# A change to a kernel

A Trainium2 kernel in raw Bass for eight cores. Each change is traced through the code before it is run; then its result is given, and at the end why.

## The inputs

From the reference program:

~~~python
D_MODEL = 1024
BATCH = 1
SEQ = 1024
DEPTH = 2
CHUNK = 64
N_EVEN = (DEPTH + 1) // 2
N_ODD = DEPTH // 2
D_FF = 4 * D_MODEL
RMS_EPS = 1e-6
RET_WIDTH = D_MODEL // 2
RET_HEADS = 4
RET_HEAD_DIM = RET_WIDTH // RET_HEADS
RET_ROPE_BASE = 10000.0
GN_EPS = 1e-5
POOL_WIDTH = D_MODEL - RET_WIDTH
POOL_WINDOWS = (2, 4, 8, 16)
POOL_GROUPS = len(POOL_WINDOWS)
POOL_GROUP_DIM = POOL_WIDTH // POOL_GROUPS
AB_IN_WIDTH = 4 * RET_WIDTH + POOL_WIDTH
AB_OUT_WIDTH = RET_WIDTH + POOL_WIDTH
ATT_HEADS = 16
ATT_HEAD_DIM = D_MODEL // ATT_HEADS
LEFT_CHUNKS = 8
BAND = (LEFT_CHUNKS + 1) * CHUNK
REL_CLIP = 128
N_REL = 2 * REL_CLIP + 1
NEG_INF = -1e30
kernel_name = "hybrid_retention_pool_chunkattn_trunk"
_drawn_inputs = setup_inputs
def setup_inputs(seed: int = 0) -> dict:
    key = jax.random.key(seed)
    ks = jax.random.split(key, 16)
    f32 = jnp.float32
    def nrm(k, shape, scale):
        return jax.random.normal(k, shape, f32) * scale
    return {
        "x": nrm(ks[0], (BATCH, SEQ, D_MODEL), 1.0),
        "mix_norm": 1.0 + nrm(ks[1], (DEPTH, D_MODEL), 0.05),
        "ffn_norm": 1.0 + nrm(ks[2], (DEPTH, D_MODEL), 0.05),
        "w_ffn_in": nrm(ks[3], (DEPTH, D_MODEL, D_FF), D_MODEL ** -0.5),
        "w_ffn_out": nrm(ks[4], (DEPTH, D_FF, D_MODEL), D_FF ** -0.5),
        "ab_w_in": nrm(ks[5], (N_EVEN, D_MODEL, AB_IN_WIDTH), D_MODEL ** -0.5),
        "ab_gn_gain": 1.0 + nrm(ks[6], (N_EVEN, RET_WIDTH), 0.05),
        "ab_w_pool": nrm(ks[7], (N_EVEN, POOL_GROUPS, POOL_GROUP_DIM, POOL_GROUP_DIM), POOL_GROUP_DIM ** -0.5),
        "ab_pool_scale": 1.0 + nrm(ks[8], (N_EVEN, POOL_WIDTH), 0.1),
        "ab_w_out": nrm(ks[9], (N_EVEN, AB_OUT_WIDTH, D_MODEL), AB_OUT_WIDTH ** -0.5),
        "c_w_qkv": nrm(ks[10], (N_ODD, D_MODEL, 3 * D_MODEL), D_MODEL ** -0.5),
        "c_rel_bias": nrm(ks[11], (N_ODD, ATT_HEADS, N_REL), 0.5),
        "c_w_out": nrm(ks[12], (N_ODD, D_MODEL, D_MODEL), D_MODEL ** -0.5),
        "final_norm": 1.0 + nrm(ks[13], (D_MODEL,), 0.05),
    }
def setup_inputs(seed=0):
    import zlib
    import numpy as np
    out = dict(_drawn_inputs(seed))
    spreads = {}
    factors = {'ab_gn_gain': 2.897, 'c_rel_bias': 2.669}
    for name, (base, spread) in spreads.items():
        noise = np.random.default_rng([zlib.crc32(name.encode()), seed]).standard_normal(out[name].shape)
        drawn = base * np.exp(spread * noise) if base else spread * noise
        out[name] = __import__('jax').numpy.asarray(drawn.astype(out[name].dtype))
    for name, factor in factors.items():
        out[name] = (out[name] * factor).astype(out[name].dtype)
    return out
~~~

## The kernel

This version passes the check below. Parts that the changes do not touch are left out, as marked.

~~~python
from contextlib import ExitStack
import concourse.bass as bass
from concourse import mybir
CORES = 8
P = 128
D = 1024
S = 1024
KT = D // P
OWN = S // CORES
CHUNK = 64
BACK = 8 * CHUNK
WIN = BACK + OWN
PRE = S - WIN
WB, PB = WIN // P, PRE // P
HW = WIN // 2
BANK = 512
# ... lines 17 to 19 left out
HALO = max(POOL_WINDOWS)
EDGE = max(POOL_WINDOWS)
FB = 4
PAIRS = 8
DH = 64
# ... lines 25 to 33 left out
KB = PB + WB - 1
# ... lines 35 to 38 left out
U_MLP0 = U_OUT0 + KT
# ... lines 40 to 44 left out
U_BACK1 = U_IN1 + KT * FB
N_UNITS = U_BACK1 + KT * FB
# ... lines 47 to 50 left out
PARTS = ((0, BANK), (BANK, BANK // 2), (BANK + BANK // 2, BANK // 2))
# ... lines 52 to 54 left out
IN1 = [(j, p) for js in ((0, 1), *((j,) for j in range(2, 2 * FB))) for ps in ((0, 1), (2, 3)) for j in js for p in ps]
IN1_END = [max(n for n, (i, _) in enumerate(IN1) if i == j) for j in range(2 * FB)]
HIDDEN_TURN, HIDDEN_HI = 4, 5
C_K0 = 0
# ... lines 59 to 75 stand in the diff
T_GN = T_ID + P
T_PS = T_GN + RET_HEADS
T_CNT = T_PS + GROUPS
T_KD = T_CNT + GROUPS * WB * EDGE
# ... lines 80 to 85 left out
class Chain:
    def __init__(self, eng, sem):
        self.eng, self.sem, self.k = eng, sem, 0
    def link(self, ins):
        ins.then_inc(self.sem, 1)
        self.k += 1
        self.eng.wait_ge(self.sem, self.k)
# ... lines 93 to 96 left out
def places(first, more, skip_up=False):
# ... lines 98 to 110 left out
        place, before, times = free.pop(0)
# ... lines 112 to 120 left out
def halves(x):
    return x.rearrange("p (c n) -> p c n", c=2)
def trunk(nc, weights, x_in, gains_in, small, rot, decay, w_pool, bias_in, gain_in, out):
    with ExitStack() as ctx:
        def sb(name, shape, dt=F32):
            return ctx.enter_context(nc.sbuf_tensor(name, shape, dt))
        def sem(name):
            return ctx.enter_context(nc.semaphore(name))
# ... lines 129 to 133 left out
        X = sb("X", [P, KT, WIN])
        g_at = place()
        G_hi = sb("G_hi", [P, KT, HALO + WIN], F32R)
        G_lo = sb("G_lo", [P, KT, HALO + WIN], F32R)
        a_at = place()
        A_hi = sb("A_hi", [P, KT, WIN], F32R)
        A_lo = sb("A_lo", [P, KT, WIN], F32R)
        raw = sb("raw", [P, RAW, D])
        W_hi = sb("W_hi", [P, SLOTS, D], F32R)
        W_lo = sb("W_lo", [P, SLOTS, D], F32R)
        R = sb("R", [P, S])
        T = sb("T", [P, T_ALL])
        gains = sb("gains", [P, 4 * KT])
        warm = sb("warm", [P, P])
        eps = sb("eps", [P, 2])
        WP = sb("WP", [P, GROUPS * P])
        R_tok = sb("R_tok", [P, PB + WB])
        ss_tok = sb("ss_tok", [P, PB + WB])
        sd_tok = sb("sd_tok", [P, PB + WB])
        KD = sb("KD", [P, RET_HEADS * KB])
        v_sum = sb("v_sum", [P, (PB + WB) * RET_HEADS])
        row = sb("row", [P, 4 * 2 * PAIRS])
        stat = sb("stat", [P, 8])
        gn_stat = sb("gn_stat", [P, 3 * WB + 1])
        fin = sb("fin", [P, 8])
        sum5 = sb("sum5", [P, BANK])
        m_at = place()
        M = sb("M", [P, 13184])
        PS = ctx.enter_context(nc.psum_tensor("PS", [P, 8, BANK], F32))
        PSf = PS[:, :, :].rearrange("p b n -> p (b n)")
        def m(at, n):
            return M[:, at:at + n]
        ident = T[:, T_ID:T_ID + P]
        Gp_hi = alias("Gp_hi", [P, KT, PRE], F32R, a_at)
        Gp_lo = alias("Gp_lo", [P, KT, PRE], F32R, a_at + 4 * KT * PRE)
        Xf = X[:, :, :].rearrange("p k n -> p (k n)")
# ... lines 170 to 173 left out
        kp = alias("kp", [P, PRE], F32, a_at + 4 * (WIN * (KT + 3) + KB * P))[:, :]
        state = [a_lo(f"state{h}", k, WB * P) for h, k in enumerate((5, 2, 6, 7))]
        cos, sin = m(0, S), m(1024, S)
        kT = [m(2048 + WIN * h, WIN) for h in range(RET_HEADS)]
        TR = m(4608, S)
        qT, q_dec, gate, sg, O, sq, probs = (m(5632 + WIN * i, WIN) for i in range(7))
        XP = m(5632, KT * PRE).rearrange("p (k n) -> p k n", k=KT)
        dec = m(10112, RET_HEADS * 2 * P)
        HWIN = HALO + WIN
        tok, summed = m(11136, HWIN), [m(11792, HWIN), TR[:, 0:HWIN]]
        pooled_y = m(12448, WIN)
        SQ = [TR, m(11136, S)]
        T_hi = alias("T_hi", [P, 3, PAIRS_FB, HW], F32R, m_at)
        T_lo = alias("T_lo", [P, 3, PAIRS_FB, HW], F32R, m_at + 4 * 3 * PAIRS_FB * HW)
        c_at = 6 * PAIRS_FB * HW
        c1 = [m(c_at + WIN * i, WIN) for i in (0, 1)]
        c2 = [m(c_at + WIN * (2 + i), WIN) for i in (0, 1)]
        SQ1, SS2 = c1, m(0, WIN)
        scaled = [m(c_at + WIN * (4 + i), WIN) for i in (0, 1)]
        diff, diff_g, b22_g, *t_sum = (m(c_at + WIN * 4 + HW * i, HW) for i in range(6))
        V1 = alias("V1", [P, WB, D], F32, a_at)
        ks_at = a_at + 4 * WB * D
        K_s = [[alias(f"K_s{i}{a}", [P, WIN], F32R, ks_at + 4 * WIN * (2 * i + a)) for a in (0, 1)] for i in (0, 1)]
        K_lo = [alias(f"K_lo{i}", [P, WIN], F32R, ks_at + 4 * WIN * (4 + i)) for i in (0, 1)]
        XT = m(0, D)
# ... lines 199 to 233 left out
        def product_w(x, lo):
            at = BANK * (HALF_SPLIT[x][0] % 2)
            return (W_hi, W_lo)[lo][:, HALF_SPLIT[x][0] // 2, at:at + BANK]
        def blocks4(x):
            return x.rearrange("p (m c) -> p m c", c=P)
        def product_raw(fb, j, name):
            u1, u2 = up_units(fb, j)
            if name == "M5":
                return blocks4(sum5[:, :])
            return raw_quarter(u2 if name in ("M7", "M4") else u1, name in ("M2", "M3", "M4"))
        def up_units(fb, j):
            u = U_MLP0 + 2 * KT * fb + 2 * j
            return u, u + 1
        def up_bank(j, of):
            return ((4, 5, 6), (7, 2, 3))[j % 2][of]
        def up_ps(j, of):
            return PS[:, up_bank(j, of), 0:HW]
        def w_part(u, lo):
            n = SPLIT[u][0]
            if n < SLOTS:
                return (W_hi, W_lo)[lo][:, n, :]
            n -= SLOTS
            if n < IN_G_SLOTS:
                return (in_g_hi, in_g_lo)[lo][:, n, :]
            return more[n - IN_G_SLOTS][lo][:, :]
        raw_landed = [sem(f"raw_landed{i}") for i in range(RAW + IN_X + IN_G + ONCE)]
# ... lines 260 to 266 stand in the diff
        dec_landed, wp_landed = sem("dec_landed"), sem("wp_landed")
        g_hi, g_ready, sq_ready, ss_added = sem("g_hi"), sem("g_ready"), sem("sq_ready"), sem("ss_added")
        stat_done, ss_ready, sd_ready, inv_ready = sem("stat_done"), sem("ss_ready"), sem("sd_ready"), sem("inv_ready")
        spread_done, r_ready = sem("spread_done"), sem("r_ready")
# ... lines 271 to 279 left out
        a_hi, a_ready = sem("a_hi"), sem("a_ready")
# ... lines 281 to 284 left out
        bias_landed = [sem(f"bias_landed{i}") for i in range(NBIAS)]
        s_done, negm_ready, exp_done, share_ready = sem("s_done"), sem("negm_ready"), sem("exp_done"), sem("share_ready")
        pt_done, pt_ready, o_done, o_ready = sem("pt_done"), sem("pt_ready"), sem("o_done"), sem("o_ready")
        ot_done, at_hi, at_ready = sem("ot_done"), sem("at_hi"), sem("at_ready")
# ... lines 289 to 296 stand in the diff
            sem("t_made"), sem("t_hi"), sem("t2_ready"), sem("t3_ready"), sem("t4_ready"))
        n_turned, n_hi, n_ready = sem("n_turned"), sem("n_hi"), sem("n_ready")
        h_relued, h_squared, h_turned = sem("h_relued"), sem("h_squared"), sem("h_turned")
        h_hi, h_ready = sem("h_hi"), sem("h_ready")
# ... lines 301 to 306 left out
        def window_of(c):
            return PS[:, pair_of(c):pair_of(c) + 2, 0:HW]
# ... lines 309 to 311 left out
        def o_ps(n):
            return PS[:, 5, HW:HW + DH] if n % 2 == 0 else PS[:, 7, P:P + DH] if n < 2 * PAIRS - 3 else PS[:, 3, 0:DH]
# ... lines 314 to 320 left out
        def _(sp):
            def unit(u):
                place, before = LAND[u]
                if before is not None and is_up(before):
                    fb, n = divmod(before - U_MLP0, 2 * KT)
                    sp.wait_ge(up_ready, PRODUCTS * fb + AT[n // 2, ("M3", "M4")[n % 2]] + 1)
# ... lines 327 to 333 left out
            for k in range(KT):
                if k == 0:
                    sp.dma_start(raw[:, 0, 0:BANK], weights[0, :, 0:BANK]).then_inc(first_landed, 16)
                sp.dma_start(XP[:, k, :], x_in[k, :, 0:PRE]).then_inc(xp_landed[k], 16)
                sp.dma_start(X[:, k, :], x_in[k, :, PRE:S]).then_inc(x_landed[k], 16)
# ... lines 339 to 344 left out
            for half, cols in enumerate((slice(0, Y_CUT), slice(Y_CUT, D))):
                sp.wait_ge(y_ready[half], 1)
                sp.dma_start(out[:, cols], Y[:, cols]).then_inc(out_landed, 16)
            sp.wait_ge(out_landed, 32)
        @block.gpsimd
        def _(pool):
            pool.wait_ge(x_landed[KT - 1], 16)
            pool.dma_start(T[:, :], small).then_inc(const_landed, 16)
            pool.dma_start(M[:, 0:2 * S], rot).then_inc(rot_landed, 16)
            pool.dma_start(WP[:, :], w_pool).then_inc(wp_landed, 16)
# ... lines 355 to 361 stand in the diff
                    pool.wait_ge(negm_ready, n - NBIAS + 1)
                elif n == NBIAS - 1:
                    pool.wait_ge(xt_copied, 2)
# ... lines 365 to 368 left out
        def _(pe):
            def passes(u, hi, lo):
                return (w_part(u, 0), hi), (w_part(u, 0), lo), (w_part(u, 1), hi)
            def col_unit(u, c, hi, lo, first=HALO, width=HW, order=range(KT), ready=None, before={}, prior=False):
                pe.wait_ge(w_lo, whole(u + 1))
                if c < 2:
                    pe.wait_ge(v_read, 5 + c)
                else:
                    pe.wait_ge(unit_read, c - 1)
                for n, k in enumerate(order):
                    if n in before:
                        before[n]()
                    if ready is not None:
                        pe.wait_ge(*ready(k))
                    for i, (w, x) in enumerate(passes(u, hi, lo)):
                        for half in (0, 1):
                            last = pe.matmul(PS[:, pair_of(c) + half, 0:width], w[:, P * k:P * (k + 1)],
                                             x[:, k, first + width * half:first + width * (half + 1)],
                                             start=(n == 0 and i == 0), stop=(n == KT - 1 and i == 2))
                        if prior:
                            x = Gp_hi if x is hi else Gp_lo
                            last = pe.matmul(PS[:, 4 + c % 2, 0:PRE], w[:, P * k:P * (k + 1)], x[:, k, :],
                                             start=(n == 0 and i == 0), stop=(n == KT - 1 and i == 2))
                last.then_inc(unit_done, 1)
            def row_tile(to, u, kk, hi, lo, start, stop):
                cols = slice(BANK * kk, BANK * (kk + 1))
# ... lines 395 to 401 left out
            def norm_sums(v, blocks, bank=6):
                pe.wait_ge(ss_added, KT * (v + 1))
# ... lines 404 to 407 left out
            def norm_spread(v, blocks, bank=6):
                pe.wait_ge(inv_ready, v + 1)
                spread(bank * BANK, R_tok[:, 0:blocks]).then_inc(spread_done, 1)
# ... lines 411 to 415 left out
            def turn_keys(h):
# ... lines 417 to 419 left out
                for b in range(KB):
                    of = kp[:, P * b:P * (b + 1)] if b < PB else kT[h][:, P * (b - PB):P * (b - PB + 1)]
# ... lines 422 to 464 left out
            for j in range(KT // 2):
# ... lines 466 to 469 left out
                for b, kk in [(b, kk) for b in range(PB + WB) for kk in (0, 1)] if end else [
# ... lines 471 to 475 left out
                    if b < PB:
                        hi, lo = (x[:, k, P * b:P * (b + 1)] for x in (Gp_hi, Gp_lo))
                    else:
                        at = HALO + P * (b - PB)
                        hi, lo = (x[:, k, at:at + P] for x in (G_hi, G_lo))
# ... lines 481 to 485 left out
            for h in range(RET_HEADS):
# ... lines 487 to 496 left out
                col_unit(U_K0 + h, C_K0 + h, G_hi, G_lo, before=before, prior=True)
            for h in range(RET_HEADS):
# ... lines 499 to 502 left out
                col_unit(u, c, G_hi, G_lo, before=before_q)
                col_unit(u + 1, c + 1, G_hi, G_lo, before=before_g)
                retention(h)
                col_unit(u + 2, c + 2, G_hi, G_lo, first=0, width=HWIN // 2,
                         before={RET_TURN: lambda h=h: turn_retention(h)})
            def mixed(k):
                return (head_ready, k + 1) if k < RET_HEADS else (pool_ready, k - RET_HEADS + 1)
            for n in range(KT):
# ... lines 511 to 562 stand in the diff
            def turn_queries(half):
                pe.wait_ge(q1_read, half + 1)
                for g in range(PAIRS // 2):
                    at = BANK * half + P * g
                    last = pe.transpose(PS[:, 6 + half, P * g:P * (g + 1)], Q_tok[:, at:at + P], ident)
                last.then_inc(q1_turned, 1)
            def turn_own(half):
                pe.wait_ge(qs_ready, half + 1)
                for g in range(KT // 2):
                    k = KT // 2 * half + g
                    last = pe.transpose(PS[:, 6 + half, P * g:P * (g + 1)], X[:, k, BACK:WIN], ident)
                last.then_inc(x_turned, 1)
            for u, half, j in V1_UNITS:
                pe.wait_ge(w_lo, whole(u + 1))
                for b in range(WB):
                    if j == 0 and half == 0 and b == 1:
                        norm_spread(2, WB)
                    if j == 0 and half == 0 and b == 3:
                        pe.wait_ge(unit_read, C_K1 + 1)
# ... lines 582 to 603 left out
            def key_tiles(g, ks):
                u = U_K1B + g - 1
                for k in ks:
                    if k == 0:
# ... lines 608 to 610 left out
                        else:
                            pe.wait_ge(unit_read, C_K1 + g)
# ... lines 613 to 619 left out
            def out_tile(j, half, kk):
                u, k = U_OUT1 + OUT1.index((j, half)), 2 * j + kk
                pe.wait_ge(w_lo, whole(u + 1))
                pe.wait_ge(at_ready, [i for i, (_, pairs) in enumerate(TURNED) if k in pairs][0] + 1)
                if k == 0:
                    pe.wait_ge(unit_read, C_K1 + PAIRS)
# ... lines 626 to 672 left out
            def attend(g, a):
# ... lines 674 to 677 left out
                cols = slice(DH * n, DH * (n + 1))
# ... lines 679 to 760 left out
        def _(act):
            link = Chain(act, act_step).link
            def slot_free(before):
                if isinstance(before, tuple):
                    act.wait_ge(up_done, before[1] + 1)
                else:
                    act.wait_ge(unit_done, whole(before + 1))
            def split_product(x):
                j, name = ORDER[x % PRODUCTS]
                fb = x // PRODUCTS
                (u1, u2), pair = up_units(fb, j), PAIRS_FB * fb + j
                slot_free(HALF_SPLIT[x][1])
                if name == "M1":
                    act.wait_ge(raw_landed[LAND[u1][0]], 16 * landing(u1))
                elif name == "M4":
# ... lines 776 to 782 stand in the diff
                act.wait_ge(raw_landed[LAND[u][0]], 16 * landing(u))
                before = SPLIT[u][1]
                if before is not None:
                    slot_free(before)
# ... lines 787 to 792 left out
                act.copy(w_part(u, 0), landed_at(u)).then_inc(w_hi, 1)
            def square(v, k):
                if k >= 2:
                    act.wait_ge(ss_added, KT * v + k - 1)
                act.activation(SQ1[k % 2], X[:, k, :], ACT.Square).then_inc(sq_ready, 1)
            def norm_root(v, blocks):
                act.wait_ge(ss_ready, v + 1)
                act.activation(sd_tok[:, 0:blocks], ss_tok[:, 0:blocks], ACT.Sqrt, bias=eps[:, 0:1],
                               scale=1.0 / D).then_inc(sd_ready, 1)
            def norm_factor(v, width, bank=6, func=ACT.Copy):
                act.wait_ge(spread_done, v + 1)
                act.activation(R[:, 0:width], PSf[:, bank * BANK:bank * BANK + width], func).then_inc(r_ready, 1)
# ... lines 805 to 810 left out
            for k in range(KT):
                act.wait_ge(xp_landed[k], 16)
                act.activation(Gp_hi[:, k, :], XP[:, k, :], ACT.Copy, scale=gained(0, k)).then_inc(gp_hi, 1)
                act.activation(G_hi[:, k, 0:HALO], XP[:, k, PRE - HALO:PRE], ACT.Copy, scale=gained(0, k))
                act.wait_ge(x_landed[k], 16)
                act.activation(G_hi[:, k, HALO:HWIN], X[:, k, :], ACT.Copy, scale=gained(0, k)).then_inc(g_hi, 1)
# ... lines 817 to 819 left out
            for k in range(KT):
                if k >= 2:
                    act.wait_ge(ss_added, k - 1)
                act.activation(SQ[k % 2][:, 0:PRE], XP[:, k, :], ACT.Square)
                act.activation(SQ[k % 2][:, PRE:S], X[:, k, :], ACT.Square).then_inc(sq_ready, 1)
            def decay_keys(h):
# ... lines 826 to 830 left out
                for b in range(KB):
                    at = 6 * BANK + P * b
                    last = act.activation(k_tok[:, P * b:P * (b + 1)], PSf[:, at:at + P], ACT.Copy,
                                          scale=KD[:, KB * h + b:KB * h + b + 1])
# ... lines 835 to 845 left out
            def pool_split(i):
                act.wait_ge(mix_done, i + 1)
                act.activation(A_hi[:, RET_HEADS + i, :], PSf[:, 6 * BANK:6 * BANK + WIN], ACT.Copy,
                               scale=T[:, T_PS + i:T_PS + i + 1]).then_inc(pool_hi, 1)
            for h in range(RET_HEADS):
# ... lines 851 to 857 left out
                act.wait_ge(unit_read, c + 2)
# ... lines 859 to 870 left out
                act.activation(gn_stat[:, WB:2 * WB], gn_stat[:, 0:WB], ACT.Sqrt, bias=eps[:, 1:2],
                               scale=1.0 / P).then_inc(gn_sd, 1)
                act.wait_ge(gn_done, h + 1)
                act.copy(A_hi[:, h, :], O).then_inc(head_hi, 1)
# ... lines 875 to 881 left out
            for k in range(KT):
# ... lines 883 to 886 left out
                act.wait_ge(unit_read, C_OUT0 + k + 1)
                if k % 2 == 0:
                    act.activation(G_hi[:, k, HALO:HALO + HW], X[:, k, 0:HW], ACT.Copy, scale=g).then_inc(first_hi, 1)
                    act.wait_ge(diff_made, m + 1)
                    act.activation(G_hi[:, k, HALO + HW:HWIN], diff, ACT.Copy, scale=g).then_inc(first_hi, 1)
                    if m:
                        act.wait_ge(t_made, 3 * m)
                    act.activation(diff_g, diff, ACT.Copy, scale=g).then_inc(diff_scaled, 1)
                else:
                    act.activation(b22_g, X[:, k, HW:WIN], ACT.Copy, scale=g).then_inc(b22_scaled, 1)
                    for i in range(3):
                        act.wait_ge(t_made, 3 * m + i + 1)
                        act.copy(T_hi[:, i, m, :], t_sum[i]).then_inc(t_hi, 1)
                        if i == 0:
# ... lines 901 to 910 stand in the diff
                for i, (j, name) in enumerate(ORDER):
                    pair = PAIRS_FB * fb + j
                    if i and i + EARLY < PRODUCTS:
# ... lines 914 to 937 stand in the diff
                tile_hi(fb, KT - 2)
                tile_hi(fb, KT - 1)
                u = U_MLP0 + 2 * KT * fb + KT
                for k in range(KT):
                    ahead(u, k)
                    if fb == FB - 1:
                        act.wait_ge(x_made, k + 1)
                        act.activation(G_hi[:, k, HALO:HWIN], X[:, k, :], ACT.Copy, scale=gained(2, k)).then_inc(g_hi, 1)
# ... lines 946 to 949 left out
            def copy_queries(half):
                act.wait_ge(q1_turned, half + 1)
                for a in (0, 1):
                    own = slice(DH * a, DH * (a + 1))
# ... lines 954 to 956 left out
            def copy_own(half):
                act.wait_ge(x_turned, half + 1)
                act.copy(XT[:, BANK * half:BANK * (half + 1)], PS[:, 6 + half, :]).then_inc(xt_copied, 1)
            def keys_hi(g):
                act.wait_ge(unit_read, C_K1 + g + 1)
# ... lines 962 to 968 left out
            for u, half, j in V1_UNITS:
# ... lines 970 to 972 left out
                if j == KT // 2 - 1:
                    for b in range(WB):
# ... lines 975 to 978 left out
                        act.activation(V1[:, b, BANK * half:BANK * (half + 1)], PS[:, value_bank(half, b), :], ACT.Copy,
                                       scale=R_tok[:, b:b + 1]).then_inc(v1_read, 1)
# ... lines 981 to 989 left out
            def copy_probs(n):
                act.wait_ge(pt_done, n + 1)
                act.copy(PT[n % 2], PT_PS).then_inc(pt_ready, 1)
            def outputs_hi(i):
                of, k = ot_ps(i)
                act.wait_ge(ot_done, i + 1)
                act.copy(AT_hi[:, k, :].rearrange("p g n -> p (g n)"), of).then_inc(at_hi, 1)
# ... lines 997 to 1032 left out
            def last_square(i):
                first, n = PARTS[i]
# ... lines 1035 to 1081 left out
        def _(dve):
            link = Chain(dve, dve_step).link
# ... lines 1084 to 1093 left out
            def add_squares(v, k, width):
                of, total = (SQ1 if v else SQ)[k % 2][:, 0:width], (SS2 if v == 2 else R)[:, 0:width]
# ... lines 1096 to 1113 left out
            def split_first(half, landed, ready):
                cols = slice(BANK * half, BANK * (half + 1))
# ... lines 1116 to 1193 left out
            def rotate_query(h):
# ... lines 1195 to 1206 left out
                dve.tensor_tensor(qT, qT, TR[:, win], ALU.add).then_inc(q_rot, 1)
# ... lines 1208 to 1210 left out
                dve.tensor_tensor(blocks(q_dec), blocks(qT), from_start.to_broadcast([P, WB, P]),
                                  ALU.mult).then_inc(q_decayed, 1)
            def pool_low(i):
                dve.wait_ge(pool_hi, i + 1)
                low(A_lo[:, RET_HEADS + i, :], PSf[:, 6 * BANK:6 * BANK + WIN], T[:, T_PS + i:T_PS + i + 1],
                    A_hi[:, RET_HEADS + i, :]).then_inc(pool_ready, 1)
            def pool_window(i):
# ... lines 1218 to 1223 left out
                while lag < w:
                    nxt, at = summed[step % 2], 2 * lag - 1
                    ins = dve.tensor_tensor(nxt[:, at:HWIN], cur[:, at:HWIN], cur[:, at - lag:HWIN - lag], ALU.add)
                    if step == 0:
                        ins.then_inc(unit_read, 1)
                        dve.wait_ge(unit_read, c + 1)
# ... lines 1230 to 1241 left out
                dve.tensor_tensor(edges(pooled_y), edges(pooled_y), edges(tok[:, HALO:HWIN]),
                                  ALU.subtract).then_inc(pooled, 1)
            for h in range(RET_HEADS):
# ... lines 1245 to 1257 left out
                dve.tensor_tensor(halves(gate), window_of(c + 1), halves(R[:, win]), ALU.mult).then_inc(unit_read, 1)
                dve.wait_ge(score_done, h + 1)
                for b in range(WB):
                    cols = slice(P * b, P * (b + 1))
                    dve.scalar_tensor_tensor(out=probs[:, cols], in0=PSf[:, 4 * BANK + P * b:4 * BANK + P * (b + 1)],
                                             scalar=R_tok[:, PB + b:PB + b + 1], in1=dec[:, 2 * P * h:P * (2 * h + 1)],
                                             op0=ALU.mult, op1=ALU.mult).then_inc(p_ready, 1)
# ... lines 1265 to 1273 left out
                dve.tensor_tensor(blocks(O), blocks(PSf[:, 6 * BANK:6 * BANK + WIN]), inverse.to_broadcast([P, WB, P]),
                                  ALU.mult).then_inc(o_scaled, 1)
                dve.wait_ge(ret_turned, h + 1)
                dve.scalar_tensor_tensor(out=O, in0=PSf[:, 4 * BANK:4 * BANK + WIN], scalar=T[:, T_GN + h:T_GN + h + 1],
                                         in1=gate, op0=ALU.mult, op1=ALU.mult).then_inc(gn_done, 1)
                dve.wait_ge(head_hi, h + 1)
                dve.tensor_tensor(A_lo[:, h, :], O, A_hi[:, h, :].bitcast(F32), ALU.subtract).then_inc(head_ready, 1)
                pool_window(h)
            def split_product(x):
                j, name = ORDER[x % PRODUCTS]
                fb = x // PRODUCTS
                pair = PAIRS_FB * fb + j
                def of(name):
                    return product_raw(fb, j, name)
                def put_sum(to, a, b):
                    dve.tensor_tensor(of(to), a, b, ALU.add).then_inc(up_sum, 1)
                if name == "M1":
                    for u in up_units(fb, j):
# ... lines 1292 to 1299 stand in the diff
                    put_sum("M6", of("M5"), of("M1"))
                elif name == "M2":
                    dve.wait_ge(up_sum, len(SUMS) * pair + 3)
                    put_sum("M3", of("M6"), of("M2"))
            def ahead(u, n):
                if n >= KT - 2 and u + KT < U_K1:
                    fb = (u + KT - U_MLP0) // (2 * KT)
                    for x in range(2 * (n - KT + 2), 2 * (n - KT + 3)):
                        split_product(PRODUCTS * fb + x)
                else:
                    split(u + n + 2)
            def sum_inputs(k):
                m, g = k // 2, gained(1, k)
                left, right = X[:, k, 0:HW], X[:, k, HW:WIN]
                dve.wait_ge(unit_read, C_OUT0 + k + 1)
                if k % 2 == 0:
                    dve.tensor_tensor(diff, left, right, ALU.subtract).then_inc(diff_made, 1)
# ... lines 1317 to 1320 left out
                    low(G_lo[:, k, HALO + HW:HWIN], diff, g, G_hi[:, k, HALO + HW:HWIN]).then_inc(first_ready, 1)
                    return
                dve.wait_ge(diff_scaled, m + 1)
                dve.scalar_tensor_tensor(out=t_sum[0], in0=right, scalar=g, in1=diff_g, op0=ALU.mult,
                                         op1=ALU.add).then_inc(t_made, 1)
                dve.wait_ge(b22_scaled, m + 1)
                dve.scalar_tensor_tensor(out=t_sum[1], in0=X[:, k - 1, HW:WIN], scalar=gained(1, k - 1), in1=b22_g,
                                         op0=ALU.mult, op1=ALU.subtract).then_inc(t_made, 1)
                dve.wait_ge(t_made, 3 * m + 1)
                dve.scalar_tensor_tensor(out=t_sum[2], in0=left, scalar=g, in1=t_sum[0], op0=ALU.mult,
                                         op1=ALU.subtract).then_inc(t_made, 1)
                for i, ready in enumerate((t2_ready, t3_ready, t4_ready)):
                    if i == 1:
                        dve.wait_ge(b2_hi, m + 1)
                        low(G_lo[:, k, HALO:HWIN], X[:, k, :], g, G_hi[:, k, HALO:HWIN]).then_inc(b2_ready, 1)
                    dve.wait_ge(t_made, 3 * m + i + 1)
                    dve.wait_ge(t_hi, 3 * m + i + 1)
                    dve.tensor_tensor(T_lo[:, i, m, :], t_sum[i], T_hi[:, i, m, :].bitcast(F32),
                                      ALU.subtract).then_inc(ready, 1)
            for k in range(KT):
# ... lines 1341 to 1347 stand in the diff
                sum_inputs(k)
                if k == KT - 1:
                    split_product(EARLY - 1)
                    split_product(EARLY)
                add_squares(1, k, WIN)
            def tile_lo(fb, n):
                dve.wait_ge(a_hi, KT * fb + n + 1)
                dve.tensor_tensor(A_lo[:, n, :], (c1, c2)[n % 2][n // 2 % 2], A_hi[:, n, :].bitcast(F32),
                                  ALU.subtract).then_inc(a_ready, 1)
            for fb in range(FB):
# ... lines 1358 to 1397 stand in the diff
                        dve.wait_ge(r_ready, 2)
                    dve.wait_ge(unit_done, whole(u + k + 1))
                    dve.tensor_tensor(halves(scaled[k % 2]), window_of(c + k), halves(R[:, 0:WIN]),
                                      ALU.mult).then_inc(unit_read, 1)
                    dve.wait_ge(unit_read, c + k + 1)
                    last = dve.tensor_tensor(X[:, k, :], X[:, k, :], scaled[k % 2], ALU.add)
                    if fb == FB - 1:
                        last.then_inc(x_made, 1)
                        dve.wait_ge(x_made, k + 1)
                        dve.wait_ge(g_hi, KT + k + 1)
                        low(G_lo[:, k, HALO:HWIN], X[:, k, :], gained(2, k), G_hi[:, k, HALO:HWIN]).then_inc(g_ready, 1)
                        add_squares(2, k, WIN)
            def keys_in(g):
# ... lines 1411 to 1413 left out
                dve.tensor_tensor(halves(K_in), PS[:, 0:2, 0:HW], halves(R[:, 0:WIN]), ALU.mult).then_inc(unit_read, 1)
            def keys_split(g):
                dve.wait_ge(k1_hi, g + 1)
                dve.wait_ge(unit_read, C_K1 + g + 1)
# ... lines 1418 to 1436 left out
            for u, half, j in V1_UNITS:
# ... lines 1438 to 1443 left out
                if j == KT // 2 - 1:
                    dve.wait_ge(unit_done, whole(u + 2))
                    dve.tensor_scalar(Q_tok[:, BANK * half:BANK * (half + 1)], PS[:, 6 + half, :], R_tok[:, WB - 1:WB],
                                      DH ** -0.5, ALU.mult, ALU.mult).then_inc(q1_read, 1)
            def biased(n):
# ... lines 1449 to 1451 left out
                dve.tensor_tensor_reduce(halves(prob[n % 4]), PS[:, 2 + 2 * a:4 + 2 * a, 0:HW], halves(bias[n % NBIAS]), -1.0,
                                         3.0e38, ALU.add, ALU.min, row[:, n:n + 1]).then_inc(negm_ready, 1)
            def output(n):
                dve.wait_ge(o_done, n + 1)
                dve.wait_ge(share_ready, n // 2 + 1)
                dve.tensor_scalar(O_tok[:, DH * n:DH * (n + 1)], o_ps(n), row[:, 32 + n:33 + n], None,
                                  ALU.mult).then_inc(o_ready, 1)
# ... lines 1459 to 1461 left out
            def outputs_lo(i):
                of, k = ot_ps(i)
                dve.wait_ge(at_hi, i + 1)
                dve.tensor_tensor(AT_lo[:, k, :].rearrange("p g n -> p (g n)"), of,
                                  AT_hi[:, k, :].rearrange("p g n -> p (g n)").bitcast(F32),
                                  ALU.subtract).then_inc(at_ready, 1)
# ... lines 1468 to 1501 left out
            def residual(half):
                cols = slice(BANK * half, BANK * (half + 1))
                dve.wait_ge(unit_done, whole(U_OUT1 + OUT1.index((KT // 2 - 1, half)) + 1))
                dve.tensor_tensor(XT[:, cols], XT[:, cols], PS[:, half, :], ALU.add).then_inc(xt_added, 1)
            def residual_last(half):
                dve.wait_ge(unit_done, whole(U_BACK1 + KT * FB // 2 * (half + 1)))
                for i in LAST_PARTS[half]:
                    first, n = PARTS[i]
# ... lines 1510 to 1513 left out
                for i in LAST_PARTS[half]:
                    first, n = PARTS[i]
# ... lines 1516 to 1584 left out
def kernel(x, mix_norm, ffn_norm, w_ffn_in, w_ffn_out, ab_w_in, ab_gn_gain, ab_w_pool, ab_pool_scale, ab_w_out,
# ... lines 1586 to 1606 left out
    for fb in range(FB):
        cols = slice(fb * D, (fb + 1) * D)
# ... lines 1609 to 1659 left out
~~~

## The check

Each version is built for the chip and then run in the instruction-level simulator with its race detector on. The run must end, and the outputs must be finite and agree with the reference within bounds. A version can fail by a data race, a semaphore race, a deadlock, NaN or inf, wrong values, a read of memory that it has not written, or a refusal by the build. The simulator fills memory that was never written with NaN and refuses most reads of bytes that still belong to an earlier tile.

## Change 1, to the kernel above

~~~diff
--- before.py
+++ after.py
@@ -59,17 +59,19 @@
 C_HEAD = C_K0 + RET_HEADS
 C_OUT0 = C_HEAD + 3 * RET_HEADS
 C_MLP0 = C_OUT0 + KT
-C_K1 = C_MLP0 + 2 * KT * FB
+C_K1 = C_MLP0 + KT * FB
 PAIRS_FB = KT // 2
 PRODUCTS = 7 * PAIRS_FB
 SUMS = ("M5", "M7", "M6", "M3")
+MINUS = ("M6", "M7", "M4")
 HALF_SLOTS = 2 * SLOTS
 EARLY = HALF_SLOTS - 1
 def product_order():
     order = []
-    for j in range(PAIRS_FB):
-        order += [(j, "M1"), (j, "M5"), (j, "M6")] + [(j - 1, "M4")] * (j > 0) + [(j, "M2"), (j, "M7"), (j, "M3")]
-    return order + [(PAIRS_FB - 1, "M4")]
+    for j in range(PAIRS_FB - 1):
+        order += [(j, "M1"), (j, "M5"), (j, "M2")] + [(j - 1, "M4")] * (j > 0) + [(j, "M6"), (j, "M3"), (j, "M7")]
+    j = PAIRS_FB - 1
+    return order + [(j, "M1"), (j, "M5"), (j - 1, "M4"), (j, "M6"), (j, "M2"), (j, "M7"), (j, "M3"), (j, "M4")]
 ORDER = product_order()
 AT = {jm: x for x, jm in enumerate(ORDER)}
 T_ID = 0
@@ -260,7 +262,7 @@
         w_hi, w_lo, unit_done, unit_read = sem("w_hi"), sem("w_lo"), sem("unit_done"), sem("unit_read")
         x_landed = [sem(f"x_landed{i}") for i in range(KT)]
         xp_landed = [sem(f"xp_landed{i}") for i in range(KT)]
-        x_again = [sem(f"x_again{i}") for i in range(KT)]
+        x_again = [sem(f"x_again{i}") for i in (0, 1)]
         const_landed, const_set, rot_landed = sem("const_landed"), sem("const_set"), sem("rot_landed")
         gains_landed, first_landed, first_lo = sem("gains_landed"), sem("first_landed"), sem("first_lo")
         gp_hi, gp_ready = sem("gp_hi"), sem("gp_ready")
@@ -289,8 +291,8 @@
         xt_added, xt_sq, xt_sd, xt_inv, xg_ready = (
             sem("xt_added"), sem("xt_sq"), sem("xt_sd"), sem("xt_inv"), sem("xg_ready"))
         up_hi, up_ready, up_done, up_sum = sem("up_hi"), sem("up_ready"), sem("up_done"), sem("up_sum")
-        q_kept, c11_read, u_made, v_made = sem("q_kept"), sem("c11_read"), sem("u_made"), sem("v_made")
-        c22_made, x_made = sem("c22_made"), sem("x_made")
+        q_kept, r_kept, u_kept, q_read = sem("q_kept"), sem("r_kept"), sem("u_kept"), sem("q_read")
+        c12_made, c22_made, c21_made, x_made = sem("c12_made"), sem("c22_made"), sem("c21_made"), sem("x_made")
         diff_made, first_hi, first_ready = sem("diff_made"), sem("first_hi"), sem("first_ready")
         diff_scaled, b22_scaled, b2_hi, b2_ready = sem("diff_scaled"), sem("b22_scaled"), sem("b2_hi"), sem("b2_ready")
         t_made, t_hi, t2_ready, t3_ready, t4_ready = (
@@ -355,7 +357,7 @@
             pool.dma_start(dec, decay).then_inc(dec_landed, 16)
             pool.wait_ge(pv_done, WB * RET_HEADS)
             for k in range(KT):
-                pool.dma_start(X[:, k, :], x_in[k, :, PRE:S]).then_inc(x_again[k], 16)
+                pool.dma_start(X[:, k, :], x_in[k, :, PRE:S]).then_inc(x_again[k // 4], 16)
             pool.wait_ge(r_ready, 3)
             for n in range(2 * PAIRS):
                 if n >= NBIAS:
@@ -511,52 +513,66 @@
                 col_unit(U_OUT0 + n, C_OUT0 + n, A_hi, A_lo, first=0, order=(0, 1, 2, 4, 5, 6, 3, 7),
                          ready=mixed if n == 0 else None, before={4: lambda: pool_product(GROUPS - 1)} if n == 0 else {})
             t1, t2 = slice(HALO, HALO + HW), slice(HALO + HW, HWIN)
-            def product(fb, j, name, bank, start, hi, lo, ready=None):
+            def product(fb, j, name, bank, start, of, ready=None):
                 x = PRODUCTS * fb + AT[j, name]
                 pe.wait_ge(up_ready, x + 1)
                 for m in range(PAIRS_FB):
                     if ready is not None and fb == 0 and j == 0:
                         pe.wait_ge(ready, m + 1)
-                    for i, (w, b) in enumerate(((0, hi(m)), (0, lo(m)), (1, hi(m)))):
+                    hi, lo = of(m)
+                    for i, (w, b) in enumerate(((0, hi), (0, lo), (1, hi))):
                         last = pe.matmul(up_ps(j, bank), product_w(x, w)[:, P * m:P * (m + 1)], b,
                                          start=start and m == 0 and i == 0, stop=(m == PAIRS_FB - 1 and i == 2),
                                          skip_group_check=True)
                 last.then_inc(up_done, 1)
-            def up_m4(fb, j):
-                pe.wait_ge(c22_made, PAIRS_FB * fb + j + 1)
-                product(fb, j, "M4", 2, False, lambda m: T_hi[:, 2, m, :], lambda m: T_lo[:, 2, m, :], t4_ready)
+            def left(k):
+                return G_hi[:, k, t1], G_lo[:, k, t1]
+            def right(k):
+                return G_hi[:, k, t2], G_lo[:, k, t2]
+            def summed(i, m):
+                return T_hi[:, i, m, :], T_lo[:, i, m, :]
             for fb in range(FB):
-                for j in range(PAIRS_FB):
+                for j, name in ORDER:
                     pair = PAIRS_FB * fb + j
-                    c = C_MLP0 + 2 * KT * fb + 2 * j
-                    if j >= 2:
-                        pe.wait_ge(c11_read, pair - 1)
-                    product(fb, j, "M1", 0, True, lambda m: G_hi[:, 2 * m, t1], lambda m: G_lo[:, 2 * m, t1], first_ready)
-                    if j:
-                        pe.wait_ge(unit_read, c - 2 if j == 1 else c - 3)
-                    product(fb, j, "M5", 1, True, lambda m: G_hi[:, 2 * m, t2], lambda m: G_lo[:, 2 * m, t2], first_ready)
-                    if j >= 2:
-                        pe.wait_ge(unit_read, c - 2)
-                    product(fb, j, "M6", 2, True, lambda m: T_hi[:, 0, m, :], lambda m: T_lo[:, 0, m, :], t2_ready)
-                    if j:
-                        up_m4(fb, j - 1)
-                    pe.wait_ge(q_kept, pair + 1)
-                    product(fb, j, "M2", 0, False, lambda m: G_hi[:, 2 * m + 1, t1], lambda m: G_lo[:, 2 * m + 1, t1],
-                            b2_ready)
-                    pe.wait_ge(u_made, pair + 1)
-                    product(fb, j, "M7", 2, False, lambda m: T_hi[:, 1, m, :], lambda m: T_lo[:, 1, m, :], t3_ready)
-                    pe.wait_ge(v_made, pair + 1)
-                    product(fb, j, "M3", 1, False, lambda m: G_hi[:, 2 * m + 1, t2], lambda m: G_lo[:, 2 * m + 1, t2])
-                    if fb == 0 and j == 0:
+                    c = C_MLP0 + KT * fb
+                    if name == "M1":
+                        if j >= 2:
+                            pe.wait_ge(c21_made, pair - 1)
+                        product(fb, j, name, 0, True, lambda m: left(2 * m), first_ready)
+                    if name == "M5":
+                        if j == 1:
+                            pe.wait_ge(unit_read, c)
+                        if j >= 2:
+                            pe.wait_ge(c12_made, pair - 1)
+                        product(fb, j, name, 2, True, lambda m: right(2 * m), first_ready)
+                    if name == "M2":
+                        if j >= 2:
+                            pe.wait_ge(q_read, pair - 1)
+                        product(fb, j, name, 1, True, lambda m: left(2 * m + 1), b2_ready)
+                    if name == "M6":
+                        pe.wait_ge(q_kept, pair + 1)
+                        product(fb, j, name, 0, False, lambda m: summed(0, m), t2_ready)
+                    if name == "M3":
+                        pe.wait_ge(r_kept, pair + 1)
+                        product(fb, j, name, 2, False, lambda m: right(2 * m + 1))
+                    if name == "M7":
+                        pe.wait_ge(u_kept, pair + 1)
+                        product(fb, j, name, 0, False, lambda m: summed(1, m), t3_ready)
+                    if name == "M4":
+                        pe.wait_ge(c22_made, pair + 1)
+                        product(fb, j, name, 0, False, lambda m: summed(2, m), t4_ready)
+                    if fb == 0 and (j, name) == (0, "M7"):
                         norm_sums(1, WB, bank=0)
-                    if fb == 0 and j == 1:
+                    if fb == 0 and (j, name) == (1, "M7"):
                         norm_spread(1, WB, bank=0)
-                up_m4(fb, PAIRS_FB - 1)
                 if fb == 0:
                     pe.wait_ge(r_ready, 2)
+                pe.wait_ge(c12_made, PAIRS_FB * (fb + 1))
+                pe.wait_ge(q_read, PAIRS_FB * (fb + 1))
+                pe.wait_ge(c21_made, PAIRS_FB * (fb + 1))
                 for n in range(KT):
                     i = 2 * KT * fb + KT + n
-                    col_unit(U_MLP0 + i, C_MLP0 + i, A_hi, A_lo, first=0,
+                    col_unit(U_MLP0 + i, C_MLP0 + KT * fb + n, A_hi, A_lo, first=0,
                              ready=(lambda k, fb=fb: (a_ready, KT * fb + k + 1)) if n == 0 else None)
             col_unit(U_K1, C_K1, G_hi, G_lo, ready=lambda k: (g_ready, KT + k + 1))
             norm_sums(2, WB)
@@ -776,7 +792,8 @@
                     act.wait_ge(raw_landed[LAND[u2][0]], 16 * landing(u2))
                 elif name in SUMS:
                     act.wait_ge(up_sum, len(SUMS) * pair + SUMS.index(name) + 1)
-                act.copy(blocks4(product_w(x, 0)), product_raw(fb, j, name)).then_inc(up_hi, 1)
+                act.activation(blocks4(product_w(x, 0)), product_raw(fb, j, name), ACT.Copy,
+                               scale=-1.0 if name in MINUS else 1.0).then_inc(up_hi, 1)
             def split(u):
                 if u >= N_UNITS:
                     return
@@ -901,10 +918,15 @@
                             act.activation(G_hi[:, k, HALO:HWIN], X[:, k, :], ACT.Copy, scale=g).then_inc(b2_hi, 1)
                 square(1, k)
             def tile_hi(fb, n):
-                c_tile = (c1, c2)[n % 2][n // 2 % 2]
-                act.wait_ge(unit_read, C_MLP0 + 2 * KT * fb + n + 1)
-                cols = slice(0, WIN) if n % 2 else slice(HW, WIN)
-                link(act.activation(c_tile[:, cols], c_tile[:, cols], ACT.Relu))
+                pair, c_tile = PAIRS_FB * fb + n // 2, (c1, c2)[n % 2][n // 2 % 2]
+                if n % 2 == 0:
+                    act.wait_ge(q_read, pair + 1)
+                    act.wait_ge(c12_made, pair + 1)
+                    link(act.activation(c_tile, c_tile, ACT.Relu))
+                else:
+                    act.wait_ge(c22_made, pair + 1)
+                    act.wait_ge(c21_made, pair + 1)
+                    link(act.activation(c_tile[:, HW:WIN], c_tile[:, HW:WIN], ACT.Relu, scale=-1.0))
                 link(act.activation(c_tile, c_tile, ACT.Square))
                 act.copy(A_hi[:, n, :], c_tile).then_inc(a_hi, 1)
             for fb in range(FB):
@@ -914,24 +936,30 @@
                         split_product(PRODUCTS * fb + i + EARLY)
                     elif i in (PRODUCTS - 4, PRODUCTS - 2):
                         split(U_MLP0 + 2 * KT * fb + KT + (i == PRODUCTS - 2))
+                    if name not in ("M2", "M3", "M7"):
+                        act.wait_ge(up_done, PRODUCTS * fb + i + 1)
                     if name == "M1":
+                        if fb == 0 and j < 2:
+                            act.wait_ge(ss_added, 2 * KT)
                         if j >= 2:
-                            act.wait_ge(a_ready, KT * fb + 2 * j - 2)
-                        act.wait_ge(up_done, PRODUCTS * fb + i + 1)
-                        act.copy(c2[j % 2][:, 0:HW], up_ps(j, 0)).then_inc(q_kept, 1)
+                            act.wait_ge(a_ready, KT * fb + 2 * j - 3)
+                        act.copy(c1[j % 2][:, 0:HW], up_ps(j, 0)).then_inc(q_kept, 1)
                         if i == 0:
                             split_product(PRODUCTS * fb + EARLY - 1)
                             split_product(PRODUCTS * fb + EARLY)
                         if j:
                             tile_hi(fb, 2 * j - 2)
-                    if name == "M2":
-                        if fb == 0 and j == 0:
-                            act.wait_ge(ss_added, 2 * KT)
-                        act.wait_ge(up_done, PRODUCTS * fb + i + 1)
-                        act.activation(c1[j % 2][:, 0:HW], up_ps(j, 0), ACT.Relu).then_inc(c11_read, 1)
-                        if j:
-                            tile_hi(fb, 2 * j - 1)
-                    if fb == 0 and i == AT[1, "M6"]:
+                    if name == "M5":
+                        if j >= 2:
+                            act.wait_ge(a_ready, KT * fb + 2 * j - 2)
+                        act.copy(c2[j % 2][:, HW:WIN], up_ps(j, 2)).then_inc(r_kept, 1)
+                    if name == "M4":
+                        act.activation(c2[j % 2][:, 0:HW], up_ps(j, 0), ACT.Relu, scale=-1.0).then_inc(c21_made, 1)
+                    if name == "M6":
+                        act.copy(c1[j % 2][:, HW:WIN], up_ps(j, 0)).then_inc(u_kept, 1)
+                    if name == "M3" and j:
+                        tile_hi(fb, 2 * j - 1)
+                    if fb == 0 and i == AT[1, "M3"]:
                         norm_root(1, WB)
                     if fb == 0 and i == AT[2, "M5"]:
                         norm_factor(1, WIN, bank=0, func=ACT.Square)
@@ -1292,8 +1320,12 @@
                         dve.wait_ge(raw_landed[LAND[u][0]], 16 * landing(u))
                     put_sum("M5", of("M7"), of("M4"))
                 dve.wait_ge(up_hi, x + 1)
-                dve.tensor_tensor(blocks4(product_w(x, 1)), of(name), blocks4(product_w(x, 0)).bitcast(F32),
-                                  ALU.subtract).then_inc(up_ready, 1)
+                hi, lo = blocks4(product_w(x, 0)).bitcast(F32), blocks4(product_w(x, 1))
+                if name in MINUS:
+                    dve.scalar_tensor_tensor(out=lo, in0=of(name), scalar=-1.0, in1=hi, op0=ALU.mult,
+                                             op1=ALU.subtract).then_inc(up_ready, 1)
+                else:
+                    dve.tensor_tensor(lo, of(name), hi, ALU.subtract).then_inc(up_ready, 1)
                 if name == "M1":
                     put_sum("M7", of("M7"), of("M1"))
                     dve.wait_ge(up_sum, len(SUMS) * pair + 2)
@@ -1341,7 +1373,7 @@
                 ahead(U_OUT0, k)
                 if k == 0:
                     pool_low(GROUPS - 1)
-                dve.wait_ge(x_again[k], 16)
+                dve.wait_ge(x_again[k // 4], 4 * 16)
                 dve.wait_ge(unit_done, whole(U_OUT0 + k + 1))
                 dve.tensor_tensor(halves(X[:, k, :]), halves(X[:, k, :]), window_of(C_OUT0 + k),
                                   ALU.add).then_inc(unit_read, 1)
@@ -1358,40 +1390,36 @@
                 for i, (j, name) in enumerate(ORDER):
                     pair = PAIRS_FB * fb + j
                     c11, c12 = halves(c1[j % 2])[:, 0], halves(c1[j % 2])[:, 1]
-                    c21, c22 = halves(c2[j % 2])[:, 0], halves(c2[j % 2])[:, 1]
-                    if name not in ("M1", "M2"):
+                    c22 = halves(c2[j % 2])[:, 1]
+                    if name in ("M2", "M3", "M7"):
                         dve.wait_ge(up_done, PRODUCTS * fb + i + 1)
-                    if name == "M5":
+                    if name == "M2":
                         dve.wait_ge(q_kept, pair + 1)
-                        dve.tensor_tensor(c22, c21, up_ps(j, 1), ALU.add).then_inc(v_made, 1)
-                    if name == "M6":
-                        dve.tensor_tensor(c12, c21, up_ps(j, 2), ALU.subtract).then_inc(u_made, 1)
+                        dve.tensor_tensor(c11, c11, up_ps(j, 1), ALU.add).then_inc(q_read, 1)
                         if j:
                             tile_lo(fb, 2 * j - 2)
-                    if name == "M7":
-                        dve.wait_ge(v_made, pair + 1)
-                        dve.tensor_tensor(c22, up_ps(j, 2), c22, ALU.subtract).then_inc(c22_made, 1)
                     if name == "M3":
-                        dve.wait_ge(u_made, pair + 1)
-                        dve.tensor_tensor(c12, c12, up_ps(j, 1), ALU.add).then_inc(unit_read, 1)
+                        dve.wait_ge(u_kept, pair + 1)
+                        dve.tensor_tensor(c12, c12, up_ps(j, 2), ALU.add).then_inc(c12_made, 1)
                         if j:
                             tile_lo(fb, 2 * j - 1)
-                    if name == "M4":
-                        dve.tensor_tensor(c21, up_ps(j, 2), c21, ALU.subtract).then_inc(unit_read, 1)
+                    if name == "M7":
+                        dve.wait_ge(r_kept, pair + 1)
+                        dve.tensor_tensor(c22, c22, up_ps(j, 0), ALU.add).then_inc(c22_made, 1)
                     if i == 0 and fb:
                         split_product(PRODUCTS * fb + EARLY - 1)
                     if i + EARLY < PRODUCTS and (i or fb):
                         split_product(PRODUCTS * fb + i + EARLY)
                     elif i in (PRODUCTS - 4, PRODUCTS - 2):
                         split(U_MLP0 + 2 * KT * fb + KT + (i == PRODUCTS - 2))
-                    if fb == 0 and i == AT[1, "M5"]:
+                    if fb == 0 and i == AT[1, "M2"]:
                         token_sums(1, WB, bank=0)
-                    if fb == 0 and i == AT[1, "M2"]:
+                    if fb == 0 and i == AT[1, "M7"] - 1:
                         dve.wait_ge(sd_ready, 2)
                         dve.reciprocal(R_tok[:, 0:WB], sd_tok[:, 0:WB]).then_inc(inv_ready, 1)
                 tile_lo(fb, KT - 2)
                 tile_lo(fb, KT - 1)
-                u, c = U_MLP0 + 2 * KT * fb + KT, C_MLP0 + 2 * KT * fb + KT
+                u, c = U_MLP0 + 2 * KT * fb + KT, C_MLP0 + KT * fb
                 for k in range(KT):
                     ahead(u, k)
                     if fb == 0 and k == 0:
~~~

### Trace

1. The diff, in order.
 - Constants: `C_K1` drops by `KT * FB`; `MINUS = ("M6", "M7", "M4")` is added; `product_order` is reshuffled.
 - `x_again` shrinks from 8 semaphores to 2. `v_made`, `u_made`, `c11_read` go; `r_kept`, `u_kept`, `q_read`, `c12_made`, `c21_made` come.
 - Pool engine: X reload increments `x_again[k // 4]`.
 - PE: M1, M6, M7, M4 go to up bank 0, M2 to bank 1, M5 and M3 to bank 2; new waits; down units numbered `C_MLP0 + KT * fb + n`.
 - ACT: `split_product` scales by -1 for MINUS; `tile_hi` waits and signs change; M1 goes to c1, M5 to c2, M6 to c1 high, M4 to c2 low; `ss_added` wait moves to M1.
 - DVE: negated lo parts, wait of 64 on `x_again`, new sums for M2, M3, M7, norm steps moved.

2. Algebra. Old: c11 = M1+M2, c12 = M1-M6+M5+M3, c22 = M6+M7-M1-M5, c21 = M6+M7+M4-M1. New bank 0 runs Q, Q-M6, Q-M6-M7, Q-M6-M7-M4. Copying Q-M6 to c12 and adding bank 2 (M5+M3) gives old c12. c22 = M5+Q-M6-M7 is the negative of the old one, and `ACT.Relu, scale=-1.0` restores it. c21 gets relu of the negated bank. The lo part, `in0 * -1 - hi`, matches a hi of -raw. Signs agree.

3. Order: j=0 holds M1 0, M5 1, M2 2, M6 3, M3 4, M7 5. j=1 holds M1 6, M5 7, M2 8, M4(0) 9, M6 10, M3 11, M7 12. j=2 holds M1 13 to M7 19 with M4(1) at 16. j=3 holds M1 20, M5 21, M4(2) 22, M6 23, M2 24, M7 25, M3 26, M4 27. That makes 28 = `PRODUCTS`. Are raw quarters freed too soon? SP waits on M3 for u1 and M4 for u2; M6 precedes M3 and M7 precedes M4 in each pair. M3's sum reads the M6 quarter, which persists. Sums still occur in the order M5, M7, M6, M3, so the `up_sum` counts hold.

4. `x_again`: four DMAs of 16 each make 64. Could a partial count satisfy the wait? The Trainium skill's DMA page warns that in-flight DMAs sharing a semaphore can meet an intermediate threshold. Here the only wait is `4 * 16`, the full total of that semaphore, so all four have landed.

5. PSUM reuse. j=1 uses banks 7, 2, 3. M5(1) enters bank 3 after `unit_read >= C_MLP0 + KT * fb`, which covers all previous whole units; M2(1) in bank 2 follows in PE order. j=2 reuses 4, 5, 6 behind `c21_made >= 1`, `q_read >= 1`, `c12_made >= 1` at fb=0. Before the down units all three reach `PAIRS_FB * (fb + 1)`, so banks 2 and 3 are drained. Each up pair has lost two `unit_read` increments, leaving 8 per fb; `C_K1` fits that. The bank choice in `pair_of` is left out, but the numbering moves by multiples of 8.

6. ACT at fb=0, i=0, with DVE beside it. How large is `EARLY`? `ahead` on DVE splits x = 0, 1 at n = 6 and x = 2, 3 at n = 7. The next splits are `EARLY - 1` and `EARLY`, so a gapless sequence means `EARLY` = 5 and these are x = 4 and 5. ACT's `up_hi` then stands at 4 when its fb loop starts.

7. DVE in the OUT loop at k = 7 runs `sum_inputs(7)`, then `split_product(EARLY - 1)`, `split_product(EARLY)`, and only then `add_squares(1, 7, WIN)`. `split_product(4)` contains `dve.wait_ge(up_hi, x + 1)`, thus `up_hi >= 5`.

8. Which ACT instruction makes `up_hi` 5? The start-of-iteration split is under `if i and ...`, so i = 0 skips it. The other place is inside `if name == "M1"`, `if i == 0: split_product(PRODUCTS * fb + EARLY - 1)`. In the new text these lines come first:
 `act.wait_ge(up_done, 1)`, then `if fb == 0 and j < 2: act.wait_ge(ss_added, 2 * KT)`, then the copy to c1, then the split.

9. Can `ss_added` be 16 at that point? `square(v, k)` waits `KT * v + k - 1` and `norm_sums(v)` waits `KT * (v + 1)`, so the counter gains one per `add_squares` call. After v = 0 it is 8; after `add_squares(1, 6)` it is 15. The sixteenth is `add_squares(1, 7)`, which DVE places behind `split_product(4)`. ACT has issued `square(1, 7)` in its own k = 7 trip, but that does not raise `ss_added`.

10. The cycle: ACT waits for `ss_added >= 16`; DVE owes it after passing `up_hi >= 5`; ACT owes `up_hi` 5 after passing its `ss_added` wait. Could another engine break it? `up_hi` is incremented by ACT's `split_product` and `ss_added` by the squares on DVE. PE finishes product 0 (x = 0 is split, `first_ready` reaches 4 during k = 6), so `up_done` 1 comes and does not help. It then runs at most the products already split, 0 to 3, and stalls.

11. Could ACT have done x = 4 in a hidden line before the loop? The unchanged i = 0 block does x = 4 and 5 for every fb, and a second copy would shift the `up_hi` counts that DVE tests as x + 1. In the previous version the same `ss_added` wait stood at `name == "M2"`, past the i = 0 splits, because M1 went to c2, while c1 doubles as `SQ1`. Moving Q into c1 took the wait along to M1, where it now stands ahead of the splits that DVE needs.

12. Remaining places, briefly. Norm 1: DVE token sums at 8, ACT root at 11, DVE reciprocal at the end of 11, PE spread after 12, ACT factor at 14; no cycle. c1 reuse at j >= 2 waits `a_ready` 2j-3 of that fb (tile 2j-4), and c2 waits 2j-2; both match. `tile_hi(0, 1)` at 11 follows M4(0) at 9 in ACT order and needs `c22_made` 1 from DVE at 5. Nothing here is met earlier.

13. Weighing: the wait cycle among ACT and DVE at the first M1 of fb = 0 arises on every schedule, before any output is stored. The arithmetic, bank use and `x_again` counts look sound but are never exercised to the end. The expected result is that the program stops with ACT, DVE and PE waiting.

Verdict before the run: it deadlocks (chance of passing: 3 in 100).

### Result

The version deadlocked.

~~~text
DeadlockException: Deadlock detected!
simulate(): machine quiescent with 8 timeline(s) still parked — deadlock:
  Core 0: ACT waits for DVE, DVE waits for ACT.
  Core 0: ACT is stuck at I-7617 (TensorCopy, kernel.py:946): ss_added (Sem149) is 15 and must be >= 16. DVE I-9570 (TensorTensor, kernel.py:1129) would add 1, but comes 3 instructions after I-9565, where DVE is stuck; 8 more instructions would add to it.
  Core 0: DVE is stuck at I-9565 (TensorTensor, kernel.py:1328): up_hi (Sem214) is 4 and must be >= 5. ACT I-7620 (Activation, kernel.py:795) would add 1, but comes 2 instructions after I-7617, where ACT is stuck; 107 more instructions would add to it.
  Core 0: PL is stuck at I-503 (DMACopy, kernel.py:367): r_ready (Sem155) is 1 and must be >= 3. ACT I-7707 (Activation, kernel.py:821) would add 1, but comes 55 instructions after I-7617, where ACT is stuck; 1 more instruction would add to it.
  Core 0: PE is stuck at I-2384 (EventSemaphore, just before kernel.py:524): q_kept (Sem218) is 0 and must be >= 1. ACT I-7617 (TensorCopy, kernel.py:946) would add 1, but ACT is stuck at it; 15 more instructions would add to it.
  Core 0: SP is stuck at I-170 (DMACopy, kernel.py:335): up_ready (Sem215) is 4 and must be >= 5. DVE I-9565 (TensorTensor, kernel.py:1328) would add 1, but DVE is stuck at it; 107 more instructions would add to it.
~~~

## Trying a fix

Steps 6 to 11 found this fault. ACT's `TensorCopy` I-7617 holds step 8's `ss_added` wait, 15 of 16; DVE I-9565 holds step 7's `up_hi` wait, 4 of 5. PE, PL and SP are stuck behind them. The repair must issue both initial splits before that wait and keep it before the copy.

~~~diff
--- before.py
+++ after.py
@@ -940,4 +940,7 @@
                         act.wait_ge(up_done, PRODUCTS * fb + i + 1)
                     if name == "M1":
+                        if i == 0:
+                            split_product(PRODUCTS * fb + EARLY - 1)
+                            split_product(PRODUCTS * fb + EARLY)
                         if fb == 0 and j < 2:
                             act.wait_ge(ss_added, 2 * KT)
@@ -945,7 +948,4 @@
                             act.wait_ge(a_ready, KT * fb + 2 * j - 3)
                         act.copy(c1[j % 2][:, 0:HW], up_ps(j, 0)).then_inc(q_kept, 1)
-                        if i == 0:
-                            split_product(PRODUCTS * fb + EARLY - 1)
-                            split_product(PRODUCTS * fb + EARLY)
                         if j:
                             tile_hi(fb, 2 * j - 2)
~~~

ACT now raises `up_hi` to 6 without needing the last square. DVE passes both splits, runs `add_squares(1, 7, WIN)` and brings `ss_added` to 16, so the copy can overwrite `c1` safely. Split order and counts stay the same, and the M3 and M7 sums already exist. The risk is a second fault in what never ran: the new bank order, the signs, or left-out lines such as `pair_of`. The printed waits look consistent, so passing is likely. Chance of passing: 86 in 100.

The patched version passed the check.

The run confirms that the two splits can go ahead of the `ss_added` wait, and that bank order, signs and counts hold in the simulator; the patched version was not run on a chip. The patch cures the fault: the wait still guards `c1`. It gives up issuing the first copy of each `fb` ahead of those splits, though only `fb == 0` has the wait. The try's "must" is too strict: on DVE, moving `add_squares(1, k, WIN)` ahead of the two splits at `k == KT - 1` would by the printed lines also open the cycle; some lines of `add_squares` are left out, and this was not run.

## Why change 1 failed

The rule comes from the code and the message: on in-order queues a wait can never be met if every remaining increment that could meet it stands behind a wait that needs this engine's later work. Before the change the splits stood ahead of the `ss_added` wait, which protected these lines. By the code the engines would hold on the same semaphores on a chip, so the run would hang there too (not run).

The trace in hindsight. The verdict before the run was right, by the right cause; steps 7 to 10 decided it.

Step 13 is wrong on one point: it says the `x_again` counts are never exercised to the end, but DVE passed every wait of 64, on both semaphores (the last at `k == KT - 1`), before it stopped. Step 10's bound "at most" 0 to 3 holds; PE finishes M1, M5 and M2 (0 to 2), then stops before M6 on `q_kept`, which is 0.

Step 6 inferred `EARLY` = 5 from a gapless sequence, as the value of `SLOTS` is left out; the printed `up_hi` count agrees. Step 11 ruled out a hidden extra split by inference, and the message bears it out. Most of the code in steps 2, 3, 5 and 12 was not reached by the failing run; the patched version keeps its arithmetic, bank use and counts, and passed.

To carry over. When a result moves into a buffer that serves another phase as scratch and its guarding wait moves earlier on the queue, list what that engine now issues only after the wait, and check that the engine owing the count needs none of it first.
